# A change to a kernel

A Trainium2 kernel in raw Bass. Each change is traced through the code before it is run; then its result is given, and at the end why.

## The inputs

From the reference program:

~~~python
D_MODEL = 1024
BATCH = 1
SEQ = 256
DEPTH = 2
DEC_BATCH = 8
DEC_SEQ = 4
PAST_LEN = 1024
PAGE_SIZE = 128
N_AB = (DEPTH + 1) // 2
N_C = DEPTH // 2
MLA_HEADS = 8
Q_LORA = 384
KV_LORA = 256
NOPE_DIM = 64
ROPE_DIM = 32
QK_DIM = NOPE_DIM + ROPE_DIM
V_DIM = 64
ROPE_THETA = 10000.0
Q_BLOCK = 128
GLA_HEADS = 4
GLA_DK = 128
GLA_DV = 128
GLA_GATE_RANK = 16
GLA_TAU = 16.0
GLA_CHUNK = 64
S5_GROUP = 16
S5_GROUPS = D_MODEL // S5_GROUP
S5_STATE = 64
DT_MIN = 0.001
DT_MAX = 0.1
D_FF = 4 * D_MODEL
PLE_DIM = 256
EPS = 1e-6
IN_SPLITS = (Q_LORA, KV_LORA, ROPE_DIM, GLA_HEADS * GLA_DK, GLA_HEADS * GLA_DK,
             GLA_HEADS * GLA_DV, GLA_GATE_RANK, GLA_HEADS * GLA_DV)
IN_AB = sum(IN_SPLITS)
MIX_AB = MLA_HEADS * V_DIM + GLA_HEADS * GLA_DV
kernel_name = 'mla_gla_s5_hybrid_step'
~~~

The reference program's inputs, by name, type and shape:

~~~text
x_prompt: float32 [1, 256, 1024]
x_sample: float32 [8, 4, 1024]
cache_ckv: float32 [1, 80, 128, 256]
cache_kpe: float32 [1, 80, 128, 32]
state_gla: float32 [1, 8, 4, 128, 128]
state_s5_re: float32 [1, 8, 64, 64]
state_s5_im: float32 [1, 8, 64, 64]
page_table: int32 [8, 8]
p_prompt: float32 [2, 1, 256, 256]
p_sample: float32 [2, 8, 4, 256]
g_norm_ab: float32 [1, 1024]
w_in_ab: float32 [1, 1024, 2736]
g_qlat: float32 [1, 384]
w_uq: float32 [1, 384, 768]
g_kvlat: float32 [1, 256]
w_ukv: float32 [1, 256, 1024]
g_qh: float32 [1, 96]
g_kh: float32 [1, 96]
w_gla_a2: float32 [1, 16, 512]
b_gla_a: float32 [1, 512]
g_gla_o: float32 [1, 128]
w_out_ab: float32 [1, 1024, 1024]
g_norm_c: float32 [1, 1024]
s5_a_re: float32 [1, 64, 64]
s5_a_im: float32 [1, 64, 64]
s5_log_dt: float32 [1, 64]
s5_b_re: float32 [1, 64, 64, 16]
s5_b_im: float32 [1, 64, 64, 16]
s5_c_re: float32 [1, 64, 16, 64]
s5_c_im: float32 [1, 64, 16, 64]
s5_d: float32 [1, 1024]
w_glu: float32 [1, 1024, 2048]
g_norm_mlp: float32 [2, 1024]
w_up: float32 [2, 1024, 4096]
w_down: float32 [2, 4096, 1024]
g_norm_ple: float32 [2, 1024]
w_ple_gate: float32 [2, 1024, 1024]
w_ple_proj: float32 [2, 256, 1024]
~~~

## The kernel

This version passes the check below. Parts that the changes do not touch are left out, as marked.

~~~python
from contextlib import ExitStack
import numpy as np
import concourse.bass as bass
from concourse import mybir
F32 = mybir.dt.float32
F32R = mybir.dt.float32r
I32 = mybir.dt.int32
ALU = mybir.AluOpType
ACT = mybir.ActivationFunctionType
AX = mybir.AxisListType
P = 128
D, DB = 1024, 8
TP, NS, TS = 256, 8, 4
TN = NS * TS
T = TP + TN
H, NOPE, ROPE, VD = 8, 64, 32, 64
QK = NOPE + ROPE
QB, KB = 3, 2
PAGE, NPG, POOL = 128, 8, 80
NG = NS * NPG // 4
NP = NS * NPG // 2
SLOTS = 34
# ... lines 23 to 28 stand in the diff
JP = TP // TS
EPS = 1e-6
SCALE = float(QK) ** -0.5
RING = 5
WUK = 32 + 256 + 32 + 256
AHEAD = 2
UNIT = 2048
NEG = -1e30
UNITS = (["cq01", "cq2kv0", "kv1x"] + ["gq0", "gq1", "gk0", "gk1", "gv0", "gv1", "gr0", "gr1"]
# ... lines 38 to 40 left out
         + [f"up1_{i}" for i in range(16)] + [f"down1_{i}" for i in range(16)] + ["proj1"] + [f"gate1_{i}" for i in range(4)])
U = {n: i for i, n in enumerate(UNITS)}
SPLITS = [i for i in range(len(UNITS)) if i <= U["gr1"] or U["up0_0"] <= i <= U["up0_15"] or i >= U["glu0"]]
NIN = U["gr1"] + 1
# ... lines 45 to 51 stand in the diff
    for name, n in sizes:
        out[name] = (at, n)
        at += n
    return out, at
CONST, NCONST = lay([("ident", 128), ("tri", 128), ("tri4", 32), ("causal", 384), ("newmask", 32),
                     ("perm", 128), ("cosN", T), ("sinN", T), ("cosC", 256), ("sinC", 256), ("page4", 4),
                     ("seqmask", 8)])
PARAM, NPARAM = lay([("g_ab", 8), ("g_mlp0", 8), ("g_ple0", 8), ("g_mlp1", 8), ("g_ple1", 8),
# ... lines 60 to 68 left out
class Groups:
    def __init__(self):
        self.of = {}
        self.order = {"main": 0, "side": 0}
        self.freed = [0] * 8
    def add(self, name, kind, readers=1, bank=None):
# ... lines 75 to 77 left out
        self.of[name] = (kind, bank, n + 1, self.freed[bank], readers)
        self.order[kind] += 1
        self.freed[bank] += readers
def turns(i):
    return range(3 * i - 3, 3 * i) if 1 <= i <= 4 else range(0)
def plan():
# ... lines 84 to 95 stand in the diff
        for i in range(4):
            main((n, i))
    for u in range(2):
        for tt in range(3):
            main(("gv", u, tt))
# ... lines 101 to 107 stand in the diff
        main(("q", h), 2)
    for h in range(H):
        main(("k", h), 2)
    for h in range(H):
        side(("qss", h))
        side(("qrot", h))
    for tt in range(2):
# ... lines 115 to 143 left out
    for tt in range(1, 3):
# ... lines 145 to 180 left out
    for L in range(2):
# ... lines 182 to 222 left out
def program(nc, ins, outs):
    g = plan()
    ctx = ExitStack()
    with ctx:
        sb = lambda name, n, dt=F32: ctx.enter_context(nc.sbuf_tensor(name, [P, n], dt))
        sem = lambda name: ctx.enter_context(nc.semaphore(name))
        shared = [(f"ring{i}", UNIT) for i in range(RING)] + [("nT", DB * T), ("pT", 2 * T), ("hT", DB * T), ("sq", 4 * T), ("arena", NARENA)]
        with ExitStack() as names:
# ... lines 231 to 235 left out
            split = {n: names.enter_context(nc.sbuf_tensor(f"{n}_split", [P, size], F32R)) for n, size in shared[:-1] + inside}
        with ExitStack() as names:
            inside = [("before", sum(size for _, size in shared[:-1]) + AB["temp"][0])] + [(f"in_hi{i}", UNIT) for i in range(HI[0])] + [("in_nhi", DB * T)]
            assert HI[0] * UNIT <= AB["temp"][1]
            for n, size in inside:
                split[n] = names.enter_context(nc.sbuf_tensor(f"{n}_split", [P, size], F32R))
        with ExitStack() as names:
            inside = [("to_c", sum(size for _, size in shared[:-1]) + S5A["Cre"][0])] + [(f"up_hi{i}", UNIT) for i in range(HI[1])] + [("up_nhi", DB * T), ("up_lo", DB * T)]
            assert HI[1] * UNIT + 2 * DB * T <= S5A["toep"][0] - S5A["Cre"][0]
            for n, size in inside:
                split[n] = names.enter_context(nc.sbuf_tensor(f"{n}_split", [P, size], F32R))
        with ExitStack() as names:
# ... lines 248 to 253 left out
            for n, size in inside:
                split[n] = names.enter_context(nc.sbuf_tensor(f"{n}_split", [P, size], F32R))
        with ExitStack() as names:
# ... lines 257 to 261 left out
            for n, size in inside:
                split[n] = names.enter_context(nc.sbuf_tensor(f"{n}_split", [P, size], F32R))
        whole = {n: sb(n, size) for n, size in shared}
        ring = [whole[f"ring{i}"] for i in range(RING)]
        nT, pT, hT, sq, arena = (whole[n] for n in ("nT", "pT", "hT", "sq", "arena"))
        rs = sb("rs", T)
        const = sb("const", NCONST)
        par = sb("par", NPARAM)
# ... lines 270 to 273 left out
        tmp = sb("tmp", 600)
        PS = [ctx.enter_context(nc.psum_tensor(f"ps{i}", [P, 512], F32)) for i in range(8)]
# ... lines 276 to 283 left out
        cst = lambda name, **s: view(const, *CONST[name], **s)
        prm = lambda name, **s: view(par, *PARAM[name], **s)
        bc = lambda ap, shape: ap.broadcast_to(shape)
        by_step = lambda ap: ap.rearrange("p (i j) -> p j i", i=TS)
        h3 = view(hT, 0, DB * T, b=DB, t=T)
        n3 = view(nT, 0, DB * T, b=DB, t=T)
        sq3 = view(sq, 0, 4 * T, b=4, t=T)
        o1024, o96, o128, o1 = (ones[:, i * P:(i + 1) * P] for i in range(4))
        p3 = view(pT, 0, 2 * T, b=2, t=T)
        tA = tmp[:, 0:T]
        tB = tmp[:, T:2 * T]
# ... lines 295 to 304 left out
        gq = ab("gq", h=GH, t=T)
        gk = ab("gk", h=GH, t=T)
        gr = ab("gr", h=GH, t=T)
        gv = ab("gv", t=3, n=512)
        S = ab("S", k=NPG, b=NS, c=32)
# ... lines 310 to 319 left out
        wuk_hi = view(split["sq"], 0, KB * WUK, k=KB, n=WUK)
        wuk_lo = view(split["wuk_lo"], 0, KB * WUK, k=KB, n=WUK)
        pages_hi = view(split["hT"], 0, 2048, s=4, j=2, k=KB, n=PAGE)
        pages_lo = view(split["pages_lo"], 0, 2048, s=4, j=2, k=KB, n=PAGE)
        kpe = ab("kpe", g=NG, k=PAGE)
        qbd = ab("qbd", b=NS, k=4, c=8)
        ga = ab("ga")
        kpen = ab("kpen")
        ctok = ab("ctok")
        snew = ab("snew", b=NS, h=H, t=TS)
# ... lines 330 to 335 stand in the diff
        sq96k = view(arena, kto + 2 * H * T, H * T, h=H, t=T)
        sqlat = view(arena, AB["kh"][0], 5 * T, b=5, t=T)
        vtok = view(arena, kto + 2 * H * T, 1024, t=2, n=512)
        patt = view(arena, kto, 2 * 384, s=2, n=384)
        pTt = view(arena, kto + 768, 2 * 384, s=2, n=384)
        at = kto
# ... lines 342 to 385 left out
        lo_parts = [split[f"ring{i}"] for i in range(RING)]
        in_nhi = view(split["in_nhi"], 0, DB * T, b=DB, t=T)
# ... lines 388 to 398 left out
        def hi_part(v):
            first, slots, name = phase(v)
            if SPLITS[v] == U["proj1"]:
                return split["up1_lo"][:, 0:UNIT]
            slot = (v - first - (SPLITS[v] > U["proj1"])) % slots
            return split[f"{name}{HI_ORDER[slot] if name == 'hi' else slot}"]
# ... lines 405 to 407 left out
        as_whole = lambda ap: ap.bitcast(F32)
# ... lines 409 to 427 left out
        rsi = rs[:, 0:J]
        xt = view(sq, 0, 1024, o=2, r=2, s=SB, b=NS)
        coef = s5("coef")
# ... lines 431 to 449 stand in the diff
        page_in = [sem(f"page_in{i}") for i in range(4)]
        x_in = [sem(f"x_in{i}") for i in range(2)]
        table2_in = sem("table2_in")
# ... lines 453 to 457 left out
        half_pages = NS * NPG // 2
# ... lines 459 to 463 left out
        def result(eng, name):
            kind, bank, n = g.of[name][:3]
            eng.wait_ge(main_ready if kind == "main" else side_ready, n)
            return PS[bank]
        def bank_of(name):
            return evacuated[g.of[name][1]]
        def copied(eng, name, n=None):
            _, bank, _, before, readers = g.of[name]
            eng.wait_ge(evacuated[bank], before + (readers if n is None else n))
        def unit_done(u):
            n = UNITS[u]
            last = {"cq01": "cq1", "cq2kv0": "ckv0", "kv1x": "kpe"}.get(n)
            if last is None:
                if n[:2] in ("gq", "gk", "gr"):
                    last = (n[:2], 2 * int(n[2]) + 1)
                elif n[:2] == "gv":
                    last = ("gv", int(n[2]), 2)
                elif n[:3] == "out":
                    last = ("out", 2 * int(n[3:]) + 1)
                elif n[:2] == "up":
                    last = ("up", int(n[2]), 2 * int(n[4:]) + 1)
                elif n[:4] == "down":
                    last = ("down", int(n[4]), int(n[6:]) // 2)
                elif n[:4] == "proj":
                    last = ("proj", int(n[4]), 7)
                elif n[:4] == "gate":
                    last = ("gate", int(n[4]), 2 * int(n[6:]) + 1)
# ... lines 491 to 496 stand in the diff
        def blocks_of(i, j=None):
            at = 16 * (i // 4) + i % 4
            return slice(at, at + 13, 4) if j is None else slice(at + 8 * j, at + 8 * j + 5, 4)
        def each_block(i, j=None):
            bl = blocks_of(i, j)
            return range(bl.start, bl.stop, bl.step)
        @block.sync
        def _(sp):
# ... lines 505 to 511 stand in the diff
                        sp.wait_ge(main_ready, g.of["ol0"][2])
                    elif u >= RING:
                        sp.wait_ge(main_ready, unit_done(u - RING))
                    sp.dma_start(ring[u % RING][:, :], ins["stream"][u]).then_inc(unit_in[u % RING], 16)
            def page(n):
                return sp.value_load(table2[0:1, n:n + 1], min_val=0, max_val=POOL - 1)
            def page_pairs(lo, hi):
                for p in range(lo, hi):
                    if p >= 4:
                        sp.wait_ge(side_ready, g.of[("kb", p - 4)][2])
                    for j in range(2):
# ... lines 523 to 533 stand in the diff
            copied(sp, ("su", GH - 1, 0))
            copied(sp, ("su", GH - 1, 1))
            value_pages(sp, page, first_pages[1::2], values_first[1])
            value_pages(sp, page, second_pages[1::2], values_second[1])
            sp.wait_ge(side_ready, g.of[("kb", NP - 1)][2])
            sp.dma_start(hT[:, :], ins["x_by_step"]).then_inc(x_again, 16)
            sp.wait_ge(main_ready, g.of["ol0"][2])
            value_pages(sp, page, last_pages[1::2], values_last[1])
            weights(first, len(UNITS))
            for lo, hi in ((0, 2), (2, 4), (4, 6), (6, 7), (7, 8)):
                sp.wait_ge(h_gated, 16 + hi)
                sp.dma_start(outs["y"][:, lo * T:hi * T], hT[:, lo * T:hi * T]).then_inc(y_out, 16)
            sp.wait_ge(y_out, 16 * 5)
        @block.gpsimd
        def _(pool):
            for i, v in enumerate((1.0 / 1024, 1.0 / 96, 1.0 / 128, 1.0)):
                pool.memset(ones[:, i * P:(i + 1) * P], v).then_inc(ones_set, 1)
            pool.memset(eps[:, :], EPS).then_inc(ones_set, 1)
            pool.memset(ga[0:32, :], 1.0).then_inc(ga_one, 1)
            pool.memset(ctok[:, 256:257], 1.0).then_inc(value_ones, 1)
            pool.memset(ab("qbd"), 0.0).then_inc(qbd_zero, 1)
            pool.memset(ab("qpe"), 0.0).then_inc(qbd_zero, 1)
            pool.dma_start(table[0:1, :], ins["table"]).then_inc(table_in, 16)
# ... lines 557 to 566 stand in the diff
            pool.dma_start(pT[:, :], ins["p"][0]).then_inc(p_in0, 16)
            pool.wait_ge(ckvn_ready, 1)
            pool.dma_start(outs["ckv"], ab("ckvn")).then_inc(out_done, 16)
            copied(pool, "kpe")
            pool.dma_start(outs["kpe"], kpen[64:96, :]).then_inc(out_done, 16)
            for p in range(AHEAD):
                pool.wait_ge(page_hi, p + 1)
                pool.tensor_tensor(pages_lo[:, p % 4].rearrange("p j k n -> p (j k n)"), pages[:, p % 4].rearrange("p j k n -> p (j k n)"),
                                   as_whole(pages_hi[:, p % 4].rearrange("p j k n -> p (j k n)")), ALU.subtract).then_inc(first_split, 1)
            pool.wait_ge(main_ready, g.of[("k", H - 1)][2])
            pool.wait_ge(wuk_hi_ready, 2)
            for cols in (slice(32, 288), slice(320, WUK)):
                pool.tensor_tensor(wuk_lo[:, :, cols], wuk[:, :, cols], as_whole(wuk_hi[:, :, cols]), ALU.subtract).then_inc(wuk_split, 1)
# ... lines 580 to 582 left out
            pool.wait_ge(main_ready, g.of[("att", H - 1)][2])
# ... lines 584 to 623 left out
            def link(ins):
                step[0] += 1
                ins.then_inc(pool_step, 1)
                pool.wait_ge(pool_step, step[0])
# ... lines 628 to 667 left out
        def _(pe):
            def bank(name):
                _, b, _, before, _ = g.of[name]
                if before:
                    pe.wait_ge(evacuated[b], before)
                return PS[b]
            def ready(ins, name):
                ins.then_inc(main_ready if g.of[name][0] == "main" else side_ready, 1)
# ... lines 676 to 692 left out
            def sumsq_of_two(k):
                ps = bank(("ss", k))
                pe.wait_ge(squares_added, 3 * LATE.index(k) + 3)
                pe.matmul(ps[:, 0:T], o1024, sq3[:, 0], start=True, stop=False)
                ready(pe.matmul(ps[:, 0:T], o1024, sq3[:, 1], start=False, stop=True), ("ss", k))
            def split_unit(name):
                u = U[name]
                v = SPLITS.index(u)
                pe.wait_ge(unit_split, v + 1)
                return hi_part(v), lo_parts[u % RING]
            def project_split(name, w, col, width, rhs, wait=None, blocks=DB, last=True, first=True):
                ps = bank(name) if first else PS[g.of[name][1]]
                which = range(blocks) if isinstance(blocks, int) else blocks
                wh, wl = (x[:, 0:which.stop * width].rearrange("p (k n) -> p k n", n=width) for x in w)
                for k in which:
                    if wait:
                        wait(k)
                    xh, xl = rhs(k)
                    pe.matmul(ps[:, 0:T], wh[:, k, col:col + P], xh, start=first and k == which[0], stop=False)
                    pe.matmul(ps[:, 0:T], wh[:, k, col:col + P], xl, start=False, stop=False)
                    mm = pe.matmul(ps[:, 0:T], wl[:, k, col:col + P], xh, start=False, stop=last and k == which[-1])
                if last:
                    ready(mm, name)
# ... lines 716 to 718 left out
            in_split = lambda k: (in_nhi[:, k], nlo[:, k])
            def split_wait(k):
                return lambda b: pe.wait_ge(n_split, 8 * k + b + 1)
            def up_first_units(L, rhs, use):
                for last in range(2):
                    for u in range(2):
                        w = split_unit(f"up{L}_{u}")
                        for c in range(2):
                            project_split(("up", L, 2 * u + c), w, P * c, 256, rhs, split_wait(use) if u == c == 0 else None,
                                          blocks=range(7, 8) if last else range(7), first=last == 0, last=last == 1)
                    if not last:
                        sumsq_of_two(1 + 3 * L)
            def project(name, w, col, m, width, rhs, wait=None, base=0, off=0, blocks=DB, last=True, first=True):
                ps = bank(name) if first else PS[g.of[name][1]]
                which = range(blocks) if isinstance(blocks, int) else blocks
                wv = w[:, off:off + which.stop * width].rearrange("p (k n) -> p k n", n=width)
                for k in which:
                    if wait:
                        wait(k)
                    mm = pe.matmul(ps[base:base + m, 0:T], wv[:, k, col:col + m], rhs(k), start=first and k == which[0], stop=last and k == which[-1])
                if last:
                    ready(mm, name)
# ... lines 741 to 769 stand in the diff
                    copied(pe, f"cq{i}" if first == 0 else f"ckv{i}")
                    mm = pe.matmul(ps[:, 0:T], o1, sqlat[:, first + i], start=i == 0, stop=i == n - 1)
                ready(mm, name)
            for n in ("gq", "gk"):
                for u in range(2):
                    w = split_unit(f"{n}{u}")
                    for c in range(2):
                        project_split((n, 2 * u + c), w, P * c, 256, in_split)
            for u in range(2):
                wh, wl = (x[:, 0:2048].rearrange("p (k n) -> p k n", n=256) for x in split_unit(f"gv{u}"))
# ... lines 780 to 845 left out
            ident = cst("ident")
# ... lines 847 to 1088 left out
            def mlp(L):
                if L == 1:
# ... lines 1091 to 1095 left out
                    for i in range(8):
                        for half in range(2):
                            w = split_unit(f"down{L}_{2 * i + half}")
                            project_split(("down", L, i), w, 0, P, lambda k: (a2hi[:, 16 * half + k], a2lo[:, 16 * half + k]),
                                          (lambda k: pe.wait_ge(a_split, 16 * half + k + 1)) if i == 0 else None,
                                          blocks=16, first=half == 0, last=half == 1)
# ... lines 1102 to 1146 left out
            def ple(L):
                if L == 1:
                    wp = split_unit(f"proj{L}")
                    pe.wait_ge(p_split, 1)
                    w = split_unit(f"gate{L}_0")
                    project_split(("proj", L, 0), wp, 0, D, lambda k: (phi[:, k], plo[:, k]), blocks=2)
                    project_split(("gate", L, 0), w, 0, 256, nsplit, split_wait(4), blocks=range(7), last=False)
                    sumsq_of_two(5)
                    project_split(("gate", L, 0), w, 0, 256, nsplit, split_wait(4), blocks=range(7, 8), first=False)
                    for i in range(1, 8):
                        project_split(("proj", L, i), wp, P * i, D, lambda k: (phi[:, k], plo[:, k]), blocks=2)
                        if i and i % 2 == 0:
                            w = split_unit(f"gate{L}_{i // 2}")
                        project_split(("gate", L, i), w, P * (i % 2), 256, nsplit)
                    return
                pe.wait_ge(p_in0, 16)
                wp = unit(f"proj{L}")
                for i in range(8):
                    project(("proj", L, i), wp, P * i, P, D, lambda k: p3[:, k], blocks=2)
                    if i == 0:
# ... lines 1167 to 1173 stand in the diff
                        b_turned(n)
                    if i:
                        sumsq_part(3, i - 1)
                    if i >= 5:
# ... lines 1178 to 1242 left out
        def _(act):
            step = [0]
            def link(ins):
                step[0] += 1
                ins.then_inc(act_step, 1)
                act.wait_ge(act_step, step[0])
            def squares(k):
                for b in range(DB):
                    square(k, b)
            def h_final(k, b):
                if k == 0:
                    act.wait_ge(x_in[b // 4], 16)
                elif k in (1, 2, 5):
                    copied(act, ("out", b) if k == 1 else ("down", k // 3, b))
                else:
                    act.wait_ge(h_gated, 8 * (k - 3) + b + 1)
            def square(k, b):
# ... lines 1260 to 1266 left out
                act.activation(sq3[:, slot], h3[:, b], ACT.Square).then_inc(sq_ready, 1)
            def gained_hi(k, b, gain, to=nhi):
                h_final(k, b)
                act.activation(to[:, b], h3[:, b], ACT.Copy, scale=gain[:, b:b + 1]).then_inc(n_hi, 1)
            def rsqrt(out, name, rows=P, scale=1.0, width=T):
                ps = result(act, name)
                link(act.activation(out, ps[0:rows, 0:width], ACT.Ln, scale=scale, bias=eps[0:rows, :]))
                act.activation(out, out, ACT.Exp, scale=-0.5).then_inc(bank_of(name), 1)
            def table_with_exp_and_ln():
                act.add_instruction(mybir.InstLoadActFuncSet(name=nc.get_next_instruction_name(), act_func_set_id=6, engine=mybir.EngineType.Activation))
            parts = [0]
            def hi_unit(u):
                while parts[0] < len(SPLITS) and SPLITS[parts[0]] <= u:
                    v = parts[0]
                    parts[0] += 1
                    first, slots, _ = phase(v)
                    slots += SPLITS[v] > U["proj1"]
                    act.wait_ge(unit_in[SPLITS[v] % RING], 16 * (SPLITS[v] // RING + 1))
                    if v - slots >= first:
                        act.wait_ge(main_ready, unit_done(SPLITS[v - slots]))
                    act.activation(hi_part(v)[:, :], ring[SPLITS[v] % RING][:, :], ACT.Copy).then_inc(hi_ready, 1)
            def in_ahead(name):
# ... lines 1289 to 1333 stand in the diff
            for cols in (slice(32, 288), slice(320, WUK)):
                act.activation(wuk_hi[:, :, cols], wuk[:, :, cols], ACT.Copy).then_inc(wuk_hi_ready, 1)
            def hi_page(p):
                act.wait_ge(page_in[p % 4], 32 * (p // 4 + 1))
                act.activation(pages_hi[:, p % 4], pages[:, p % 4], ACT.Copy).then_inc(page_hi, 1)
            result(act, ("gr", GH - 1))
            copied(act, "kpe")
            act.activation(sq96k[64:96], bc(kpen[64:96, :].unsqueeze(1), [32, H, T]), ACT.Square).then_inc(kpe_squared, 1)
            for h in range(H):
                ps = result(act, ("q", h))
                act.activation(sq96[0:QK, h], ps[0:QK, 0:T], ACT.Square).then_inc(bank_of(("q", h)), 1)
# ... lines 1345 to 1348 left out
            for h in range(H):
                ps = result(act, ("k", h))
                act.activation(sq96k[0:NOPE, h], ps[0:NOPE, 0:T], ACT.Square).then_inc(bank_of(("k", h)), 1)
# ... lines 1352 to 1389 left out
            for q in range(4):
                cp = act.activation(qabs[:, :, :, 8 * q:8 * q + 8], qa_ps[:, 128 * q:128 * q + 128].rearrange("p (k b c) -> p k b c", k=KB, b=NS), ACT.Copy)
# ... lines 1392 to 1451 left out
            def weights(c):
                copied(act, f"mB{c}")
                act.activation(S[:, :, 4 * c:4 * c + 4], S[:, :, 4 * c:4 * c + 4], ACT.Exp, scale=SCALE).then_inc(p_all, 1)
                new = ab("snew")[0:TN, P * c:P * c + P]
                act.activation(new, new, ACT.Exp, scale=SCALE).then_inc(p_all, 1)
# ... lines 1457 to 1528 left out
            for e in range(5):
                act.wait_ge(c_power, e + 1)
                src = craw if e == 0 else (cur, braw)[e % 2]
                for r, dst in enumerate((Cre, Cim)):
                    for half in range(2):
                        lo = 64 * half
                        act.activation(dst[lo:lo + 64, :, e, 16 * half:16 * half + 16], src[r][lo:lo + 64], ACT.Copy,
                                       scale=1.0 if r == 0 else -1.0).then_inc(c_copied, 1)
# ... lines 1537 to 1623 left out
            act.wait_ge(p_in1, 16)
            act.activation(phi, p3, ACT.Copy).then_inc(p_hi, 1)
# ... lines 1626 to 1634 left out
        def _(dve):
            step = [0]
            V = nc.vector
            def link(ins):
                step[0] += 1
                ins.then_inc(dve_step, 1)
                dve.wait_ge(dve_step, step[0])
            def norm(k, gain):
                copied(dve, ("ss", k))
# ... lines 1644 to 1651 stand in the diff
                    v = parts[0]
                    parts[0] += 1
                    dve.wait_ge(hi_ready, v + 1)
                    slot = SPLITS[v] % RING
                    V.tensor_tensor(lo_parts[slot][:, :], ring[slot][:, :], as_whole(hi_part(v)[:, :]), ALU.subtract).then_inc(unit_split, 1)
            def n_lo(k, b, of=nhi):
                dve.wait_ge(n_hi, 8 * k + b + 1)
                V.tensor_tensor(nlo[:, b], n3[:, b], as_whole(of[:, b]), ALU.subtract).then_inc(n_split, 1)
            def gained_lo(use, b, gain, of=nhi, to=nlo):
                dve.wait_ge(n_hi, 8 * use + b + 1)
                V.scalar_tensor_tensor(to[:, b], h3[:, b], gain[:, b:b + 1], as_whole(of[:, b]), ALU.mult, ALU.subtract).then_inc(n_split, 1)
            def add_squares(k, part):
                at = 3 * LATE.index(k)
                dve.wait_ge(sq_ready, 8 * k + 4 + 2 * part)
# ... lines 1666 to 1697 stand in the diff
                copied(dve, f"cq{i}", 1)
                V.tensor_scalar(cqn[:, i], ps[:, 0:T], prm("g_qlat")[:, i:i + 1], None, ALU.mult).then_inc(bank_of(f"cq{i}"), 1)
            for i in range(2):
                in_ahead(("cq2kv0", "kv1x")[i])
# ... lines 1702 to 1722 stand in the diff
                    V.tensor_scalar(ab("kpe"), ab("kpe"), prm("g_kpe"), None, ALU.mult).then_inc(ckpe_scaled, 1)
# ... lines 1724 to 1731 stand in the diff
            for c in range(4):
                if c >= 2:
                    dve.wait_ge(ckpe_ready, c - 1)
                ps = result(dve, ("krotc", c))
                V.tensor_tensor(krt[:, c % 2], ps[:, :].rearrange("p (b n) -> p b n", b=2), bc(cst("sinC").unsqueeze(1), [P, 2, 256]), ALU.mult).then_inc(bank_of(("krotc", c)), 1)
                link(V.tensor_tensor(kpc[:, c], kpc[:, c], bc(cst("cosC").unsqueeze(1), [P, 2, 256]), ALU.mult))
                copied(dve, ("krotc", c))
                V.tensor_tensor(kpc[:, c], kpc[:, c], krt[:, c % 2], ALU.add).then_inc(ckpe_ready, 1)
            cosN, sinN = cst("cosN")[64:96], cst("sinN")[64:96]
            def turned_queries(h):
                ps = result(dve, ("qrot", h))
                V.tensor_tensor(tA[64:96], ps[64:96, 0:T], sinN, ALU.mult).then_inc(bank_of(("qrot", h)), 1)
# ... lines 1744 to 1746 left out
            for h in range(H):
                ps = result(dve, ("q", h))
                copied(dve, ("q", h), 1)
                V.tensor_scalar(qh[0:QK, h], ps[0:QK, 0:T], prm("g_qh")[0:QK], None, ALU.mult).then_inc(bank_of(("q", h)), 1)
# ... lines 1751 to 1795 left out
            def key_sums(lo, hi):
                ss = ssq.rearrange("p (k b) h -> p k b h", b=NS)
# ... lines 1798 to 1892 left out
            def key_squares(c):
# ... lines 1894 to 1896 left out
                ss = ssq.rearrange("p (k b) h -> p k b h", b=NS)
# ... lines 1898 to 1936 left out
                V.tensor_scalar(diag[:, P * c:P * c + P], cst("ident"), stat[:, c:c + 1], None, ALU.mult).then_inc(diag_ready, 1)
# ... lines 1938 to 2095 left out
            V.tensor_tensor(diag_d[0:32], bc(cst("ident")[0:32, 0:32].unsqueeze(1), [32, SB, 32]), bc(cf(13)[0:32].unsqueeze(2), [32, SB, 32]),
                            ALU.mult).then_inc(d_ready, 1)
# ... lines 2098 to 2171 left out
            def lo_half(i, half):
                v = SPLITS.index(U[f"glu{i}"])
                slot, cols = U[f"glu{i}"] % RING, slice(UNIT // 2 * half, UNIT // 2 * half + UNIT // 2)
                dve.wait_ge(hi_ready, v + 1)
                V.tensor_tensor(lo_parts[slot][:, cols], ring[slot][:, cols], as_whole(hi_part(v)[:, cols]), ALU.subtract).then_inc(unit_split if half else glu_first, 1)
# ... lines 2177 to 2229 left out
def constants():
    c = np.zeros((P, NCONST), np.float32)
    def put(name, rows, a):
        at, n = CONST[name]
# ... lines 2234 to 2243 left out
    half = ROPE // 2
# ... lines 2245 to 2263 left out
def arrays(a):
    a = {k: np.asarray(v) for k, v in a.items()}
    f = np.float32
    def blocks(w):
# ... lines 2268 to 2274 left out
    at = np.cumsum([0, 384, 256, 32, 512, 512, 512, 16, 512])
    cq, ckv, kpe, gq, gk, gv, ga, gr = (win[:, at[i]:at[i + 1]] for i in range(8))
    third = blocks(np.concatenate([ckv[:, P:], kpe, ga, np.zeros((D, 2 * P - P - 48), f)], 1))
    stream = [blocks(cq[:, 0:256]), blocks(np.concatenate([cq[:, 256:], ckv[:, :P]], 1)),
# ... lines 2279 to 2294 left out
    par = np.zeros((P, NPARAM), f)
# ... lines 2296 to 2340 left out
def kernel(**inputs):
# ... lines 2342 to 2345 left out
    ins = {k: nc.dram_tensor(f"in_{k}", v.shape, mybir.dt.from_np(v.dtype), kind="ExternalInput").ap() for k, v in data.items()}
# ... lines 2347 to 2352 left out
    y, ckv, kpe = tokens(got["y"], DB).reshape(TS, J, D).transpose(1, 0, 2).reshape(T, D), tokens(got["ckv"], KB), got["kpe"].T
# ... lines 2354 to 2360 left out
~~~

## The check

Each version is built for the chip and then run in the instruction-level simulator with its race detector on. The run must end, and the outputs must be finite and agree with the reference within bounds. A version can fail by a data race, a semaphore race, a deadlock, NaN or inf, wrong values, a read of memory that it has not written, or a refusal by the build. The simulator fills memory that was never written with NaN and refuses most reads of bytes that still belong to an earlier tile.

## Change 1, to the kernel above

~~~diff
--- before.py
+++ after.py
@@ -23,6 +23,7 @@
 EARLY = 21
 GH, GD, GC = 4, 128, 64
 NCH = TP // GC
+POOL_GROUPS = 10
 FB = 32
 SB = 32
 J = TP // TS + NS
@@ -45,7 +46,7 @@
 NUP = 16
 NGLU = 8
 HI = (3, 3, 3, 4)
-LATE = (1, 2, 4, 5)
+LATE = (0, 1, 2, 4, 5)
 HI_ORDER = (1, 3, 2, 0)
 def lay(sizes):
     at, out = 0, {}
@@ -84,12 +85,13 @@
     g = Groups()
     side = lambda name, r=1: g.add(name, "side", r)
     main = lambda name, r=1: g.add(name, "main", r)
-    side(("ss", 0))
+    side(("ss", 0), 2)
     for n in ("cq0", "cq1", "cq2"):
         main(n, 2)
     main("ckv0", 2)
     main("ckv1", 2)
     main("kpe", 2)
+    side("rsT")
     side("cqss")
     side("ckvss")
     for n in ("gq", "gk"):
@@ -101,7 +103,7 @@
     for i in range(4):
         if i == 3:
             main("kpss")
-        main(("gr", i), 2)
+        main(("gr", i))
     for c in range(4):
         main(("krotc", c))
     for h in range(H):
@@ -330,6 +332,7 @@
         kpss = ab("kpss")
         lin = ab("lin")
         stat = ab("stat")
+        rs_tokens = stat[:, 48:51]
         kto, pgo, So = AB["temp"][0], AB["pages"][0], AB["S"][0]
         sq96 = view(arena, kto, H * T, h=H, t=T)
         r96 = view(arena, kto + H * T, H * T, h=H, t=T)
@@ -431,19 +434,19 @@
         cf = lambda i: coef[:, 32 * i:32 * (i + 1)]
         def sems(names):
             return [sem(n) for n in names.split()]
-        (const_in, params_in, w_in, lin_in, p_in0, p_in1, kpe_in, table_in, wukT_in, s5raw_in, x0_in, out_done) = sems("const_in params_in w_in lin_in p_in0 p_in1 kpe_in table_in wukT_in s5raw_in x0_in  out_done")
+        (const_in, params_in, w_in, lin_in, p_in0, p_in1, kpe_in, kpe_more_in, table_in, wukT_in, s5raw_in, x0_in, out_done) = sems("const_in params_in w_in lin_in p_in0 p_in1 kpe_in kpe_more_in table_in wukT_in s5raw_in x0_in  out_done")
         main_ready, side_ready, sumsq_step, atto_half = sems("main_ready side_ready sumsq_step atto_half")
         dve_step, act_step = sems("dve_step act_step")
         (ones_set, gr_gate, ga_one, value_ones, qbd_zero, s5_zero, toep_zero, sq_ready, n_ready, cqn_ready, ckvn_ready, kpeg_ready, kpe_squared, kper_ready, qh_ready, kh_ready,
          qbd_ready, qpe_ready, negmax_ready, p_exp, p_ready, softplus_ready, lg_ready, diff_ready, decay_ready, gla_ready,
          vmask_ready, gmix_ready, ckpe_squared, ckpe_scaled, ckpe_ready, m_ready, diag_ready, p_all, states_ready, ksum_ready, ssq_ready, kfactor_ready,
          gate_exp, h_gated, s5_exp, s5_sin, s5_lambda, s5_angle, b_power, c_power, b_copied, c_copied, pow_done, x_start, scan_ready,
-         hi_ready, unit_split, n_hi, n_split, a_hi, a_split, p_hi, p_split, gate_ready, pool_step, rotation_ready, turned_back, d_ready, x_ready, samples_in, wfin_ready, x_again, glu_first, squares_added, a_squared, first_squares, first_half, q_hi, q_placed, wuk_hi_ready, wuk_split, page_hi, page_split, first_split) = sems(
+         hi_ready, unit_split, n_hi, n_split, a_hi, a_split, p_hi, p_split, gate_ready, pool_step, rotation_ready, turned_back, d_ready, x_ready, samples_in, wfin_ready, x_again, glu_first, squares_added, a_squared, first_hi, piece_split, first_in, latent_factor, gate_scaled, q_hi, q_placed, wuk_hi_ready, wuk_split, page_hi, page_split, first_split) = sems(
             "ones_set gr_gate ga_one value_ones qbd_zero s5_zero toep_zero sq_ready n_ready cqn_ready ckvn_ready kpeg_ready kpe_squared kper_ready qh_ready kh_ready "
             "qbd_ready qpe_ready negmax_ready p_exp p_ready softplus_ready lg_ready diff_ready decay_ready gla_ready "
             "vmask_ready gmix_ready ckpe_squared ckpe_scaled ckpe_ready m_ready diag_ready p_all states_ready ksum_ready ssq_ready kfactor_ready "
             "gate_exp h_gated s5_exp s5_sin s5_lambda s5_angle b_power c_power b_copied c_copied pow_done x_start scan_ready "
-            "hi_ready unit_split n_hi n_split a_hi a_split p_hi p_split gate_ready pool_step rotation_ready turned_back d_ready x_ready samples_in wfin_ready x_again glu_first squares_added a_squared first_squares first_half q_hi q_placed wuk_hi_ready wuk_split page_hi page_split first_split")
+            "hi_ready unit_split n_hi n_split a_hi a_split p_hi p_split gate_ready pool_step rotation_ready turned_back d_ready x_ready samples_in wfin_ready x_again glu_first squares_added a_squared first_hi piece_split first_in latent_factor gate_scaled q_hi q_placed wuk_hi_ready wuk_split page_hi page_split first_split")
         unit_in = [sem(f"unit_in{i}") for i in range(RING)]
         s0_in = [sem(f"s0_in{i}") for i in range(2)]
         s0_out = [sem(f"s0_out{i}") for i in range(2)]
@@ -491,6 +494,9 @@
                 else:
                     last = ("glu_g", int(n[3:]))
             return g.of[last][2]
+        def kpe_pages(eng, page, i, done):
+            for j in range(4):
+                eng.dma_start(kpe[32 * j:32 * j + 32, i, :], ins["kpeT"][bass.ds(page(4 * i + j), 1)].rearrange("o p k -> (o p) k")).then_inc(done, 16)
         def value_pages(eng, page, which, done):
             for n in which:
                 eng.dma_start(value_page(n)[:, 0:256], ins["ckv"][bass.ds(page(n), 1)].rearrange("o p n -> (o p) n")).then_inc(done, 16)
@@ -505,7 +511,10 @@
             half = DB * T // 2
             for i in range(2):
                 sp.dma_start(hT[:, half * i:half * i + half], ins["x"][:, half * i:half * i + half]).then_inc(x_in[i], 16)
-            sp.dma_start(par[:, :], ins["param"]).then_inc(params_in, 16)
+                if i == 0:
+                    sp.dma_start(par[:, :], ins["param"]).then_inc(params_in, 16)
+                lo = UNIT // 2 * i
+                sp.dma_start(ring[0][:, lo:lo + UNIT // 2], ins["stream"][0][:, lo:lo + UNIT // 2]).then_inc(unit_in[0] if i else first_in, 16)
             def weights(lo, hi):
                 for u in range(lo, hi):
                     if U["out2"] <= u <= U["up0_0"]:
@@ -523,11 +532,14 @@
                         sp.dma_start(pages[:, p % 4, j].rearrange("p k n -> p (k n)"),
                                      ins["ckvT"][bass.ds(page(2 * p + j), 1)].rearrange("o p n -> (o p) n")).then_inc(page_in[p % 4], 16)
             first = U["out2"]
-            weights(0, RING)
+            weights(1, RING)
             sp.dma_start(const[:, :], ins["const"]).then_inc(const_in, 16)
             sp.dma_start(table2[0:1, :], ins["table"]).then_inc(table2_in, 16)
-            weights(RING, first)
             sp.wait_ge(table2_in, 16)
+            for u in range(RING, first):
+                weights(u, u + 1)
+                if POOL_GROUPS <= u + POOL_GROUPS - RING < NG:
+                    kpe_pages(sp, page, u + POOL_GROUPS - RING, kpe_more_in)
             sp.wait_ge(main_ready, g.of[("gr", GH - 1)][2])
             page_pairs(0, NP)
             sp.wait_ge(gmix_ready, GH)
@@ -557,10 +569,8 @@
             pool.wait_ge(table_in, 16)
             def page(n):
                 return pool.value_load(table[0:1, n:n + 1], min_val=0, max_val=POOL - 1)
-            for i in range(NG):
-                for j in range(4):
-                    pg = page(4 * i + j)
-                    pool.dma_start(kpe[32 * j:32 * j + 32, i, :], ins["kpeT"][bass.ds(pg, 1)].rearrange("o p k -> (o p) k")).then_inc(kpe_in, 16)
+            for i in range(POOL_GROUPS):
+                kpe_pages(pool, page, i, kpe_in)
             pool.dma_start(arena[:, 0:AB["cqn"][0]], ins["wu"]).then_inc(w_in, 16)
             pool.dma_start(arena[:, So + 1024:So + 2048], ins["wukT"]).then_inc(wukT_in, 16)
             pool.dma_start(lin[0:17, :], ins["lin"]).then_inc(lin_in, 16)
@@ -741,29 +751,28 @@
             nk = lambda k: n3[:, k]
             def norm_wait(k):
                 return lambda b: pe.wait_ge(n_ready, 4 * k + b + 1)
-            pe.wait_ge(ones_set, 4)
-            ps = bank(("ss", 0))
-            for i in range(DB // 2):
-                pe.wait_ge(first_squares, i + 1)
-                mm = pe.matmul(ps[:, 0:T], o1024, n3[:, 2 * i], start=i == 0, stop=i == DB // 2 - 1)
-            ready(mm, ("ss", 0))
-            first_units = [(hi_part(v), lo_parts[v]) for v in range(2)]
-            pe.wait_ge(first_half, 1)
+            first_unit = hi_part(0), lo_parts[0]
             for k in range(DB):
-                if k == DB // 2:
-                    pe.wait_ge(unit_split, 1)
+                if k % 2 == 0:
+                    pe.wait_ge(piece_split if k < 6 else unit_split, k // 2 + 1 if k < 6 else 1)
                 split_wait(0)(k)
                 for c in range(2):
-                    project_split(f"cq{c}", first_units[0], P * c, 256, in_split, blocks=range(k, k + 1), first=k == 0, last=k == DB - 1)
-            w = first_units[1]
-            pe.wait_ge(first_half, 2)
-            project_split("cq2", w, 0, 256, in_split, blocks=range(DB // 2), last=False)
-            pe.wait_ge(unit_split, 2)
-            project_split("cq2", w, 0, 256, in_split, blocks=range(DB // 2, DB), first=False)
+                    project_split(f"cq{c}", first_unit, P * c, 256, in_split, blocks=range(k, k + 1), first=k == 0, last=k == DB - 1)
+            w = split_unit("cq2kv0")
+            project_split("cq2", w, 0, 256, in_split)
+            pe.wait_ge(ones_set, 4)
+            sumsq_of_two(0)
             project_split("ckv0", w, P, 256, in_split)
             w = split_unit("kv1x")
             project_split("ckv1", w, 0, 256, in_split)
             project_split("kpe", w, P, 256, in_split)
+            pe.wait_ge(const_in, 16)
+            ps = bank("rsT")
+            copied(pe, ("ss", 0), 1)
+            for tt in range(3):
+                lo = P * tt if tt < 2 else T - P
+                mm = pe.transpose(ps[:, P * tt:P * tt + P], rs[:, lo:lo + P], cst("ident"))
+            ready(mm, "rsT")
             for name, first, n in (("cqss", 0, QB), ("ckvss", QB, KB)):
                 ps = bank(name)
                 for i in range(n):
@@ -1167,7 +1176,7 @@
                         sumsq_of_two(2)
                     if i % 2 == 0:
                         w = unit(f"gate{L}_{i // 2}")
-                    project(("gate", L, i), w, P * (i % 2), P, 256, nk, norm_wait(2 + 3 * L) if i == 0 else None)
+                    project(("gate", L, i), w, P * (i % 2), P, 256, nk, norm_wait(0) if i == 0 else None)
                     if i == 0:
                         lag_products(4)
                     for n in turns(i):
@@ -1289,45 +1298,40 @@
                 hi_unit(min(U[name] + 2, NIN - 1))
             table_with_exp_and_ln()
             act.wait_ge(ones_set, 5)
-            for b in range(DB):
-                h_final(0, b)
-                act.activation(n3[:, b], h3[:, b], ACT.Square).then_inc(sq_ready, 1)
-            hi_unit(0)
+            act.wait_ge(params_in, 16)
+            piece = UNIT // 4
+            for half in range(2):
+                for b in range(4 * half, 4 * half + 4):
+                    gained_hi(0, b, prm("g_ab"), in_nhi)
+                act.wait_ge(unit_in[0] if half else first_in, 16)
+                for n in range(2 * half, 2 * half + 2):
+                    at = piece * n
+                    act.activation(hi_part(0)[:, at:at + piece], ring[0][:, at:at + piece], ACT.Copy).then_inc(hi_ready if n == 3 else first_hi, 1)
+            parts[0] = 1
+            hi_unit(1)
+            squares(0)
             rsqrt(rs[:, :], ("ss", 0))
-            act.wait_ge(unit_in[1], 16)
-            for b in range(DB):
-                act.wait_ge(n_ready, b + 1)
-                act.activation(in_nhi[:, b], n3[:, b], ACT.Copy).then_inc(n_hi, 1)
-                if b >= 4:
-                    at = UNIT // 4 * (b - 4)
-                    cp = act.activation(hi_part(1)[:, at:at + UNIT // 4], ring[1][:, at:at + UNIT // 4], ACT.Copy)
-            cp.then_inc(hi_ready, 1)
-            parts[0] = 2
             for i, n in enumerate(("cq0", "cq1", "cq2", "ckv0", "ckv1")):
                 in_ahead(("cq01", "cq01", "cq2kv0", "cq2kv0", "kv1x")[i])
                 ps = result(act, n)
                 act.activation(sqlat[:, i], ps[:, 0:T], ACT.Square).then_inc(bank_of(n), 1)
-            ps = result(act, "kpe")
-            act.activation(kpen[64:96, :], ps[0:32, 0:T], ACT.Copy).then_inc(bank_of("kpe"), 1)
-            act.wait_ge(ga_one, 1)
-            act.activation(ga[0:16, :], ps[32:48, 0:T], ACT.Copy).then_inc(bank_of("kpe"), 1)
-            rsqrt(tA, "cqss", scale=1.0 / (QB * P))
-            rsqrt(tB, "ckvss", scale=1.0 / (KB * P))
-            for i in range(GH):
-                in_ahead(f"gq{i // 2}")
-                ps = result(act, ("gq", i))
-                act.activation(gq[:, i], ps[:, 0:T], ACT.Copy, scale=float(GD) ** -0.5).then_inc(bank_of(("gq", i)), 1)
+            for n, t in enumerate((tA, tB)):
+                copied(act, ("cqss", "ckvss")[n])
+                link(act.activation(t, t, ACT.Ln))
+                act.activation(t, t, ACT.Exp, scale=-0.5).then_inc(latent_factor, 1)
+            in_ahead("gq0")
+            in_ahead("gq1")
             in_ahead("gk0")
             in_ahead("gk1")
             in_ahead("gv0")
             for i in range(GH):
                 in_ahead("gv1")
                 if i == 0:
-                    act.wait_ge(kpe_in, 16 * NS * NPG)
+                    act.wait_ge(kpe_in, 16 * 4 * POOL_GROUPS)
+                    act.wait_ge(kpe_more_in, 16 * 4 * (NG - POOL_GROUPS))
                     act.activation(kpesq.rearrange("p g k -> p (g k)"), ab("kpe"), ACT.Square).then_inc(ckpe_squared, 1)
-                ps = result(act, ("gr", i))
-                act.activation(gr[:, i], ps[:, 0:T], ACT.Exp, scale=-1.0).then_inc(bank_of(("gr", i)), 1)
-                copied(act, ("gr", i), 1)
+                copied(act, ("gr", i))
+                link(act.activation(gr[:, i], (tA, tB)[i % 2], ACT.Exp, scale=-1.0))
                 link(act.activation(gr[:, i], gr[:, i], ACT.Ln, bias=1.0))
                 act.activation(gr[:, i], gr[:, i], ACT.Exp, scale=-1.0).then_inc(gr_gate, 1)
             act.wait_ge(w_in, 16)
@@ -1644,8 +1648,6 @@
                 for b in range(DB):
                     V.scalar_tensor_tensor(n3[:, b], h3[:, b], gain[:, b:b + 1], rs[:, :], ALU.mult, ALU.mult).then_inc(n_ready, 1)
             dve.wait_ge(params_in, 16)
-            for i in range(2):
-                dve.wait_ge(x_in[i], 16)
             parts = [0]
             def lo_unit(u):
                 while parts[0] < len(SPLITS) and SPLITS[parts[0]] <= u:
@@ -1666,32 +1668,20 @@
                 if part:
                     dve.wait_ge(squares_added, at + part)
                 V.tensor_tensor(sq[:, 0:2 * T], sq[:, 0:2 * T], sq[:, 2 * T:4 * T], ALU.add).then_inc(squares_added, 1)
-            def lo_half(v, half):
-                if half == 0:
-                    dve.wait_ge(hi_ready, v + 1)
-                at = UNIT // 2 * half
-                lo = V.tensor_tensor(lo_parts[v][:, at:at + UNIT // 2], ring[v][:, at:at + UNIT // 2], as_whole(hi_part(v)[:, at:at + UNIT // 2]), ALU.subtract)
-                lo.then_inc(unit_split if half else first_half, 1)
-            def first_norm():
-                copied(dve, ("ss", 0))
-                gain = prm("g_ab")
-                for b in range(DB + 1):
-                    if b < DB:
-                        V.scalar_tensor_tensor(n3[:, b], h3[:, b], gain[:, b:b + 1], rs[:, :], ALU.mult, ALU.mult).then_inc(n_ready, 1)
-                    if b:
-                        n_lo(0, b - 1, in_nhi)
-                    if b == 2:
-                        lo_half(0, 1)
             def in_ahead(name):
                 lo_unit(min(U[name] + 2, NIN - 1))
-            for i in range(DB // 2):
-                dve.wait_ge(sq_ready, 2 * i + 2)
-                V.tensor_tensor(n3[:, 2 * i], n3[:, 2 * i], n3[:, 2 * i + 1], ALU.add).then_inc(first_squares, 1)
-            lo_half(0, 0)
-            first_norm()
-            lo_half(1, 0)
-            lo_half(1, 1)
-            parts[0] = 2
+            piece = UNIT // 4
+            for half in range(2):
+                for b in range(4 * half, 4 * half + 4):
+                    gained_lo(0, b, prm("g_ab"), in_nhi)
+                for n in range(2 * half, 2 * half + 2):
+                    at = piece * n
+                    dve.wait_ge(hi_ready if n == 3 else first_hi, 1 if n == 3 else n + 1)
+                    V.tensor_tensor(lo_parts[0][:, at:at + piece], ring[0][:, at:at + piece], as_whole(hi_part(0)[:, at:at + piece]), ALU.subtract).then_inc(unit_split if n == 3 else piece_split, 1)
+            parts[0] = 1
+            lo_unit(1)
+            for part in range(3):
+                add_squares(0, part)
             for i in range(3):
                 in_ahead(("cq01", "cq01", "cq2kv0")[i])
                 ps = result(dve, f"cq{i}")
@@ -1702,21 +1692,39 @@
                 ps = result(dve, f"ckv{i}")
                 copied(dve, f"ckv{i}", 1)
                 V.tensor_scalar(ckvn[:, i], ps[:, 0:T], prm("g_kvlat")[:, i:i + 1], None, ALU.mult).then_inc(bank_of(f"ckv{i}"), 1)
+            copied(dve, ("ss", 0), 1)
+            least = sq3[:, 2]
+            V.tensor_scalar(least, PS[g.of[("ss", 0)][1]][:, 0:T], EPS, EPS, ALU.add, ALU.mult).then_inc(bank_of(("ss", 0)), 1)
+            ps = result(dve, "kpe")
+            V.tensor_tensor(kpen[64:96, :], ps[0:32, 0:T], rs[0:32, :], ALU.mult).then_inc(bank_of("kpe"), 1)
+            dve.wait_ge(ga_one, 1)
+            V.tensor_tensor(ga[0:16, :], ps[32:48, 0:T], rs[32:48, :], ALU.mult).then_inc(bank_of("kpe"), 1)
+            ps = result(dve, "rsT")
+            V.tensor_copy(rs_tokens, ps[:, 0:3 * P].rearrange("p (t n) -> p t n", t=3)[:, :, 0]).then_inc(bank_of("rsT"), 1)
+            for name, n, t in (("cqss", QB, tA), ("ckvss", KB, tB)):
+                ps = result(dve, name)
+                copied(dve, ("ss", 0))
+                V.scalar_tensor_tensor(t, ps[:, 0:T], 1.0 / (n * P), least, ALU.mult, ALU.add).then_inc(bank_of(name), 1)
             for name, n, x, done in (("cqss", QB, cqn, cqn_ready), ("ckvss", KB, ckvn, ckvn_ready)):
-                copied(dve, name)
+                dve.wait_ge(latent_factor, 1 if n == QB else 2)
                 V.tensor_tensor(x, x, bc((tA if n == QB else tB).unsqueeze(1), [P, n, T]), ALU.mult).then_inc(done, 1)
-            in_ahead("gq0")
-            in_ahead("gq1")
+            for i in range(GH):
+                in_ahead(f"gq{i // 2}")
+                ps = result(dve, ("gq", i))
+                V.scalar_tensor_tensor(gq[:, i], ps[:, 0:T], float(GD) ** -0.5, rs[:, :], ALU.mult, ALU.mult).then_inc(bank_of(("gq", i)), 1)
             for i in range(GH):
                 in_ahead(f"gk{i // 2}")
                 ps = result(dve, ("gk", i))
-                V.tensor_copy(gk[:, i], ps[:, 0:T]).then_inc(bank_of(("gk", i)), 1)
+                V.tensor_tensor(gk[:, i], ps[:, 0:T], rs[:, :], ALU.mult).then_inc(bank_of(("gk", i)), 1)
             for u in range(2):
                 for tt in range(3):
                     in_ahead(f"gv{u}")
                     m, lo = (P, 0) if tt < 2 else (TN, P - TN)
                     ps = result(dve, ("gv", u, tt))
-                    V.tensor_copy(gv[0:m, tt, 256 * u:256 * u + 256], ps[lo:lo + m, 0:256]).then_inc(bank_of(("gv", u, tt)), 1)
+                    V.tensor_scalar(gv[0:m, tt, 256 * u:256 * u + 256], ps[lo:lo + m, 0:256], rs_tokens[lo:lo + m, tt:tt + 1], None, ALU.mult).then_inc(bank_of(("gv", u, tt)), 1)
+            def gate_of(i):
+                dve.wait_ge(gr_gate, i + 1)
+                V.tensor_tensor(gr[:, i], gr[:, i], (tA, tB)[i % 2], ALU.mult).then_inc(gate_scaled, 1)
             for i in range(GH):
                 if i == 3:
                     dve.wait_ge(ckpe_squared, 1)
@@ -1724,8 +1732,13 @@
                     ps = result(dve, "kpss")
                     V.tensor_copy(kpss.rearrange("p (h j b) -> p h j b", h=2, j=4), ps[:, 0:64].rearrange("p (b h j) -> p h j b", b=NS, h=2)).then_inc(bank_of("kpss"), 1)
                 ps = result(dve, ("gr", i))
-                dve.wait_ge(gr_gate, i + 1)
-                V.tensor_tensor(gr[:, i], gr[:, i], ps[:, 0:T], ALU.mult).then_inc(bank_of(("gr", i)), 1)
+                if i >= 2:
+                    dve.wait_ge(gate_scaled, i - 1)
+                V.tensor_tensor((tA, tB)[i % 2], ps[:, 0:T], rs[:, :], ALU.mult).then_inc(bank_of(("gr", i)), 1)
+                if i:
+                    gate_of(i - 1)
+            gate_of(GH - 1)
+            dve.wait_ge(gate_scaled, GH)
             dve.wait_ge(const_in, 16)
             dve.wait_ge(ckpe_scaled, 1)
             kpc = ab("kpe", c=4, b=2, n=256)
~~~

### Trace

1. Hunks in order.
- `POOL_GROUPS = 10`; `LATE` gains 0.
- `plan`: `("ss", 0)` has 2 readers, new side group `rsT`, `("gr", i)` has 1 reader.
- `rs_tokens = stat[:, 48:51]`.
- Semaphores: six added, `first_squares` and `first_half` removed.
- `kpe_pages` helper. SP loads `ring[0]` in halves (`first_in`, `unit_in[0]`) and groups 10 to 15 (`kpe_more_in`); Pool keeps groups 0 to 9.
- PE: piecewise waits, `sumsq_of_two(0)`, transposes of `rs`, `norm_wait(0)`.
- ACT: `gained_hi`, four hi pieces, `squares(0)`, Ln/Exp on `tA`, `tB`, gate read from `tA`/`tB`.
- DVE: `gained_lo`, four lo pieces, `least`, all evacuations scaled by `rs`, `gate_of`.

2. Unit 0 pieces. `piece` is 512, two k-blocks of 256. ACT copies n=0,1 after `first_in` 16 and n=2,3 after `unit_in[0]` 16; `first_hi` reaches 3, `hi_ready` 1. DVE waits `first_hi` 1, 2, 3, then `hi_ready` 1. PE waits `piece_split` 1, 2, 3 at k=0, 2, 4 and `unit_split` 1 at k=6. Is `unit_in[0]` miscounted later? It still gets one 16 for unit 0, and unit 5, which brings 32, is issued after `unit_done(0)`. Each wait has one source.

3. Normed input. `gained_hi(0, b)` waits `x_in[b // 4]`, and `act.wait_ge(params_in, 16)` precedes it. DVE lost its `x_in` waits; `gained_lo` waits `n_hi` b+1, which follows them. `n_hi` and `n_split` still total 8 for use 0. The eight `n_ready` increments of `first_norm` are gone: the old `norm_wait(2)` asked 8+b+1, the new `norm_wait(0)` asks b+1, which agrees.

4. Squares. `add_squares(0, part)` waits `sq_ready` 4, 6, 8; `sumsq_of_two(0)` waits `squares_added` 3, after `pe.wait_ge(ones_set, 4)`. Later norms shift by 3 on both engines through `LATE.index`. ACT still issues eight squares for k=0, so `8 * k` holds. The slot choice and waits of `square` are left out.

5. A cycle early on? ACT: pieces, `hi_unit(1)` (`hi_ready` 2), squares, `rsqrt`. DVE: pieces, `lo_unit(1)`, three adds. PE: cq0, cq1, cq2 (`unit_split` 2), `("ss", 0)`. Every wait points to an earlier item. PE produces side groups as ss0, rsT, cqss, ckvss, which is the `plan` order. DVE frees them in that order too: `least`, `rs_tokens`, `tA`, `tB`. `rsT` needs ACT's `rsqrt`, and cqss needs cq0 to cq2 evacuated, which precede `least`. The bank rotation in `add` is left out.

6. A cycle later? DVE `in_ahead("gq0")` wants `hi_ready` 6; ACT gives it after both `latent_factor` increments, `unit_done(2)` (kpe) and `unit_in[0]` 32. At i=2 `lo_unit(6)` needs `("gq", 1)` from PE, which needs `unit_split` 4, given at cq2. SP: u=5 to 10 gives groups 10 to 15, and `out2` lies beyond index 10, so all six are issued: 6×4×16 = 384, ACT's wait. Pool gives 10×4×16 = 640, also matched. Group 15 follows the weight wait `unit_done(5)`, `("gk", 1)`, which does not depend on ACT's gate loop. Both waits are full totals, and `table2_in` is waited before any `page`.

7. PSUM readers. Bank of ss0: ACT's Ln reads, its Exp increments to 1; DVE reads after `copied(dve, ("ss", 0), 1)` and brings 2. PE's `copied(pe, ("ss", 0), 1)` can therefore only be met first by ACT. kpe gets two DVE increments, as `main("kpe", 2)` says; ACT and Pool wait for both. cqss, ckvss, gq, gr and rsT have one DVE reader each, and ACT now reads SBUF copies. No two engines meet in a bank.

8. `least = sq3[:, 2]`, elements 576 to 863 of `sq`. The last add reads it; `squares_added` 3, PE's ss0, ACT's `rsqrt`, then DVE's wait order the overwrite. Its readers wait `copied(dve, ("ss", 0))`, value 2. `wuk_hi` covers 2×576 = 1152 elements, all of `sq`; ACT writes it after `copied(act, "cqss")` and `copied(act, "ckvss")`, the completions of both reads. The printed early Pool memsets do not touch `sq`; the writer of the pad columns of `wuk_hi` is left out.

9. `tA`, `tB` in the gate loop. i=0: DVE writes `tA`, ACT reads after `copied(act, ("gr", 0))`. i=1: DVE writes `tB`, then `gate_of(0)` waits `gr_gate` 1. i=2: `gate_scaled` 1 says `gate_of(0)` and so ACT's read are done before `tA` is rewritten. i=3: `gate_scaled` 2 frees `tB`; `gate_of(2)`, `gate_of(3)`, then `gate_scaled` 4 precedes `turned_queries`. The i=0 and i=1 writes follow DVE's own reads in the `cqn`/`ckvn` scaling with no direct wait; fourteen evacuations and waits on PE lie between, on a queue the Trainium skill, "PSUM — Partial Sum Buffer", calls strict FIFO. Later readers of `gr` are left out.

10. `rs_tokens`. Transposing `rs[:, lo:lo + P]` puts tokens on partitions; lo = 0, 128, 160. For tt=2 partitions 96 to 127 hold tokens 256 to 287, matching `ps[lo:lo + m]` with lo = 96, m = 32. The three outputs fill 384 fp32 columns of one bank without accumulating, after `const_in`. Is the same-engine read as a pointer scalar stale? The Trainium skill, "VectorE: DVE Perf Modes", warns that a statistic is read stale by the next op, and that a semaphore or one intervening op removes this. Here twelve DVE ops intervene, and `dve.wait_ge(latent_factor, 1)` follows the completion of the DVE op issued after the copy. The width of `stat` is left out.

11. Operands. Each new DVE op has one PSUM input at most. `ps[32:48]` with `rs[32:48]`, and `ps[96:128]` with `rs_tokens[96:128]`, start in the same quadrant; `dve.wait_ge(ga_one, 1)` moved with the `ga` write. `gate_of` has both SBUF inputs at partition 0. Four more semaphores are taken, and no SBUF is added.

12. Values. With raw = W·(g·x), the true latent is raw·rs and 1/rs² = ss+EPS. The normed latent is raw / sqrt(mean raw² + EPS·(ss+EPS)); `least` is `(ss + EPS) * EPS`, and `t` is sum/(n·128) + `least`, positive for Ln. kpe, ga, gq, gk, gv and gr are each multiplied once by `rs`, equal on all partitions because `o1024` sums into every row. The gate is sigmoid of the scaled value times the scaled value.

13. Weighing. No count, cycle, bank conflict or formula in the printed lines fails. The riskiest new access is the scalar read of `rs_tokens`, ordered only through `dve.wait_ge(latent_factor, ...)` and the intervening ops; next is the first rewrite of `tA`. A data race there is possible but not shown. The forecast is that the version passes.

Verdict before the run: it passes the check (chance of passing: 73 in 100).

### Result

The version passed the check. It also gave the right result on a Trainium2 chip.

## Why change 1 passed

A near version failed with a data race:

~~~text
RaceCondition: Single-core race (core 0)
WRITE(tmp) without proper synchronization with prior op READ(tmp) which is DVE instruction #55, but this WRITE is only synchronized with DVE instructions through #53.
Prior Instruction I-11347 : DVE TensorTensor wait:S[gr_gate]>=1 out=[dt.float32@arena_set+12832:[[32896, 128], [1, 288]]] in=[dt.float32@arena_set+12832:[[32896, 128], [1, 288]], dt.float32@tmp_set:[[600, 128], [1, 288]]] op=AluOpType.mult  update:S[gate_scaled]++1
[cut]
~~~

From that version to this one:

~~~diff
--- before.py
+++ after.py
@@ -1733,8 +1733,11 @@
                     V.tensor_copy(kpss.rearrange("p (h j b) -> p h j b", h=2, j=4), ps[:, 0:64].rearrange("p (b h j) -> p h j b", b=NS, h=2)).then_inc(bank_of("kpss"), 1)
                 ps = result(dve, ("gr", i))
+                if i >= 2:
+                    dve.wait_ge(gate_scaled, i - 1)
                 V.tensor_tensor((tA, tB)[i % 2], ps[:, 0:T], rs[:, :], ALU.mult).then_inc(bank_of(("gr", i)), 1)
                 if i:
                     gate_of(i - 1)
             gate_of(GH - 1)
+            dve.wait_ge(gate_scaled, GH)
             dve.wait_ge(const_in, 16)
             dve.wait_ge(ckpe_scaled, 1)
~~~

The place most open to failure was the gate loop, where `tA` and `tB` are reused in turn. At i=0 DVE writes `tA`. At i=1 `gate_of(0)` reads it after `dve.wait_ge(gr_gate, i + 1)` and raises `gate_scaled` to 1. At i=2 DVE writes `tA` again, and at i=3 `tB` again.

The code orders these rewrites with `dve.wait_ge(gate_scaled, i - 1)`: value 1 at i=2, value 2 at i=3. The same wait covers ACT's read, because `gr_gate` is raised after ACT's linked `Exp` of the buffer.

The near version lacked that line, and also `dve.wait_ge(gate_scaled, GH)` after the loop. Its message shows a write to `tmp` unordered against a read of `tmp` by a DVE `TensorTensor` that waits `gr_gate` >= 1, reads 288 elements and updates `gate_scaled`. That is `gate_of(0)`. The write is cut from the message, but the numbers fix it. Counted in the printed code, DVE #53 is the i=0 write of `tA`, #54 the i=1 write of `tB`, #55 `gate_of(0)` and #56 the i=2 write of `tA`. The wait on `gr_gate` 1, which ACT raises after waiting for #53, accounts for "through #53".

The deciding rule comes from the message: a write must be synchronized with an earlier read even when both are DVE instructions, and issue order alone did not count. The Trainium skill, "VectorE: DVE Perf Modes", measures stale data for a same-engine read after a write; it does not state this write-after-read case. The near version on the chip: not run.

The trace in hindsight. Step 9 decided it: `gate_scaled` 1 and 2 free `tA` and `tB`; the near run names the `tA` case.

Step 10 is false in "twelve DVE ops intervene": cqss and ckvss 2, scalings 2, gq 4 and gk 4 make 12, but the `in_ahead` calls add five `lo_unit` subtractions (units 5 to 9), so 17 ops lie between the copy and the first `gv` read; the conclusion holds. Step 11 is right in "Four more semaphores": `kpe_more_in`, `first_hi`, `piece_split`, `first_in`, `latent_factor`, `gate_scaled` are six, less two removed, four net. Step 1 is false in "all evacuations scaled by `rs`": those of cq, ckv, cqss, ckvss, rsT and kpss are not. Step 13 is false in "ordered only through" for `rs_tokens`: the `unit_split` chain named below orders that read as well.

Step 9 rested the first rewrite of `tA` on queue order; the message rejects that reason. A printed chain of waits orders it: `lo_unit(5)`, issued on DVE after both scalings, raises `unit_split` to 6, PE's `split_unit` waits for that before ("gk", 0), and DVE waits for ("gk", 0) before the gate loop. Steps 4, 5, 8, 9 and 10 rested on left-out lines.

To carry over. When a change makes DVE rotate through two scratch buffers that it also reads one trip later, check that each rewrite is ordered after the completion of the earlier DVE read by an explicit drain or by waits, directly as `dve.wait_ge(gate_scaled, i - 1)` does or through a chain of waits like that of `lo_unit(5)`; the race detector refused issue order alone here.
